# A change to a kernel

A Trainium2 kernel in raw Bass. Each change is traced through the code before it is run; then its result is given, and at the end why.

## The inputs

From the reference program:

~~~python
D_MODEL = 1024
BATCH = 1
SEQ = 512
DEPTH = 1
DEC_BATCH = 8
DEC_SEQ = 8
PAST_LEN = 4096
PAGE_SIZE = 128
EPS = 1e-6
D_FF = ((8 * D_MODEL // 3 + 127) // 128) * 128
GLA_WIDTH = D_MODEL // 2
GLA_HEADS = 4
GLA_DV = GLA_WIDTH // GLA_HEADS
GLA_DK = GLA_DV // 2
GLA_QK_WIDTH = GLA_HEADS * GLA_DK
GLA_GATE_RANK = 16
GLA_TAU = 16.0
GLA_CHUNK = 16
S5_WIDTH = D_MODEL - GLA_WIDTH
S5_P = 16
S5_GROUPS = S5_WIDTH // S5_P
S5_N = 64
S5_DT_MIN = 0.001
S5_DT_MAX = 0.1
MIX_WIDTH = GLA_WIDTH + S5_WIDTH
CROSS_HEADS = 4
CROSS_DH = D_MODEL // CROSS_HEADS
MEM_LEN = 256
IN_SIZES = (GLA_QK_WIDTH, GLA_QK_WIDTH, GLA_WIDTH, GLA_GATE_RANK, GLA_WIDTH, S5_WIDTH)
IN_WIDTH = sum(IN_SIZES)
SPLIT_POINTS = tuple(int(s) for s in np.cumsum(IN_SIZES)[:-1])
kernel_name = "hymba_gla_s5_macaron_decode_step"
~~~

The reference program's inputs, by name, type and shape:

~~~text
x_prompt: float32 [1, 512, 1024]
x_sample: float32 [8, 8, 1024]
state_gla: float32 [1, 8, 4, 64, 128]
state_s5_re: float32 [1, 8, 32, 64]
state_s5_im: float32 [1, 8, 32, 64]
cache_mem_k: float32 [1, 8, 256, 4, 256]
cache_mem_v: float32 [1, 8, 256, 4, 256]
mem_prompt: float32 [1, 256, 1024]
g_ffn1: float32 [1, 1024]
w_ffn1_gu: float32 [1, 1024, 5632]
w_ffn1_down: float32 [1, 2816, 1024]
g_mix: float32 [1, 1024]
w_in: float32 [1, 1024, 2064]
w_gla_gate: float32 [1, 16, 256]
b_gla_gate: float32 [1, 256]
g_gla_out: float32 [1, 128]
s5_lambda_re: float32 [1, 32, 64]
s5_lambda_im: float32 [1, 32, 64]
s5_log_dt: float32 [1, 32]
s5_b_re: float32 [1, 32, 64, 16]
s5_b_im: float32 [1, 32, 64, 16]
s5_c_re: float32 [1, 32, 16, 64]
s5_c_im: float32 [1, 32, 16, 64]
s5_d: float32 [1, 32, 16]
s5_w_glu: float32 [1, 32, 16, 16]
s5_b_glu: float32 [1, 32, 16]
w_out: float32 [1, 1024, 1024]
g_cross: float32 [1, 1024]
g_mem: float32 [1, 1024]
w_cq: float32 [1, 1024, 1024]
w_ckv: float32 [1, 1024, 2048]
w_co: float32 [1, 1024, 1024]
g_ffn2: float32 [1, 1024]
w_ffn2_gu: float32 [1, 1024, 5632]
w_ffn2_down: float32 [1, 2816, 1024]
g_final: float32 [1024]
~~~

## The kernel

This version passes the check below. Parts that the changes do not touch are left out, as marked.

~~~python
import math
from contextlib import ExitStack
import concourse.bass as bass
from concourse import mybir
F32 = mybir.dt.float32
F32R = mybir.dt.float32r
I32 = mybir.dt.int32
ALU = mybir.AluOpType
ACT = mybir.ActivationFunctionType
AX = mybir.AxisListType.X
P = 128
D = 1024
KD = D // P
TP, NB, BT = 512, 8, 8
TS = NB * BT
T = TP + TS
TH = T // 2
NT = (T + P - 1) // P
# ... lines 19 to 32 left out
CD = 256
# ... lines 34 to 42 left out
def hymba_kernel(nc, A, O, consts):
    with ExitStack() as ctx:
# ... lines 45 to 50 left out
        def S(name):
            if name not in sems:
                sems[name] = ctx.enter_context(nc.semaphore(name))
            return sems[name]
# ... lines 55 to 65 left out
        xh = sb("xh", [P, KD, T], F32R)
        xl = sb("xl", [P, KD, T], F32R)
# ... lines 68 to 82 left out
        MM = AR[:, 16 * T:16 * T + MW]
# ... lines 84 to 122 left out
        QM = view(MM, 9168, 2, NB, TS)
# ... lines 124 to 166 left out
        KVN = view(MM, 4096, 2, 2 * D)
        VT = view(MM, 2048, 2, D)
        V_BANK = ((0, 2), (1, 2))
        mh = view(ARr, 8 * T, KD, M)
        ml = view(ARr, 0, KD, M)
        mnat = view(MM, 2048, 2, D)
        msq = view(MM, 0, D)
        mdiag = view(MM, 1024, 2, P)
        qT = PR[:, 0:8, :]
        PT = view(AR, 8 * T, H, 2, TP)
        KB = [view(Hs, 2048 * i, 2, D) for i in range(4)]
        KB += [view(Xs, 4096, 2, D), view(Xs, 6144, 2, D), KB[0], KB[1]]
        VB = [KB[2], KB[3], KB[4], KB[5], view(MM, 0, 2, D), view(MM, 2048, 2, D), view(AR, 2048, 2, D), KB[4]]
        KBT = [[view(Hs, 8192, 2, M), view(Hs, 8704, 2, M), view(AR, 8704, 2, M), view(MM, 10240, 2, M)],
               [view(Xs, 2048 + 512 * i, 2, M) for i in range(4)]]
        pp = view(Xs, 0, H, M)
        att = view(Xs, 1024, 16)
        os = view(Xs, 1040, 2, M)
        attd = view(Xs, 1552, 16)
        ppd = view(Xs, 8192, 2, M)
        qz = view(MM, 8192, KD, NB, 4 * BT)
        PTz = view(AR, 0, 2, H, NB, 4 * BT)
        ROWS = dict(prompt=(1, 2, 4, 5), decode=(3, 6))
        EXPS = dict(prompt=(4, 8, 13, 17), decode=(9, 18))
        TURNS = dict(prompt=(1, 2, 3, 5), decode=(4, 6))
        HK, PLAIN = KD // 2, {(1, 0): 4, (2, 0): 2, (1, 2): FGROUPS[2]}
        xg = view(MM, 7168, HK, T)
        tok_h, tok_l = view(ARr, 0, HK, 4, TH), view(ARr, 8 * T, HK, 4, TH)
        tok_hf, tok_f = tok_h.bitcast(F32), view(AR, 8 * T, HK, 4, TH)
        kept = [view(acc, 0, 2, TH), view(cst, C_SCAN + 15 * G, 2, TH)]
        sum3 = view(MM, 10240, HK, P)
        sums124 = bank(4, 3, HK * P)
        e1, e2, e4, e5 = (sq[:, i // 2, i % 2 * TH:i % 2 * TH + TH] for i in range(4))
        A11, A12, S1, S2, S4, A22, S3 = range(7)
        def operand(v, j, low):
            if j >= A22:
                return (xl if low else xh)[:, 0:HK, TH + P * (j - A22):TH + P * (j - A22 + 1)]
            return view(ARr, 16 * T + 1024 * (5 * (v % 2) + j) + 512 * low, HK, P)
        def operands(v, j, n, low):
# ... lines 206 to 212 stand in the diff
        xdiag = sq[:, 0, :]
        xin = view(MM, 0, NT, D)
        row_means, roots, row_tmp = mst[:, 6:6 + NT], mst[:, 12:12 + NT], mst[:, 18:18 + NT]
        groups = []
        def add(kind, src, nblk, K, row0, cols, **kw):
            n0 = sum(g["n"] for g in groups)
            at = cols
            if len(cols) == 3:
                c0, c1, step = cols
                at = [(i // 2) * step + (c0, c1)[i % 2] for i in range(nblk)]
            groups.append(dict(kind=kind, src=src, n=nblk, K=K, row0=row0, at=at, n0=n0, **kw))
        def ffn(which):
            f0 = 0
            for i, nf in enumerate(FGROUPS):
                add("gu", A[f"w_ffn{which}_gu"], 2 * nf, KD, 0, (f0 * P, F + f0 * P, P), f0=f0 + (which - 1) * FT,
                    seven=2 * PLAIN.get((which, i), 0))
                add("down", A[f"w_ffn{which}_down"], KD, nf, f0 * P, (0, P, 2 * P),
                    norm=(1 if which == 1 else 4) if i == 2 else None, half=True)
                f0 += nf
        ffn(1)
        add("proj", A["w_in"], 8, KD, 0, [D + RANK + (4 + i) * P for i in range(4)] + [i * P for i in range(4)])
        add("proj", A["w_in"], 8, KD, 0, [(4 + i) * P for i in range(4)] + [D + RANK + i * P for i in range(4)])
        add("kv", A["w_ckv"], 16, KD, 0, (0, P, 2 * P))
        add("down", A["w_out"], KD, KD, 0, (0, P, 2 * P), norm=2, half=False)
        add("q", A["w_cq"], KD, KD, 0, (0, P, 2 * P))
        add("down", A["w_co"], KD, KD, 0, (0, P, 2 * P), norm=3, half=False)
        ffn(2)
        W_IN, KV, W_OUT, W_Q, W_O, FFN2 = 6, 8, 9, 10, 11, 12
        blocks = [(g, i) for g in groups for i in range(g["n"])]
        sevens = {n for n, (g, i) in enumerate(blocks) if i >= g.get("seven", g["n"])}
        units = [n for n in sorted(sevens) if blocks[n][1] % 2 == 0]
        seven_groups = [g for g in groups if g["kind"] == "gu" and g["seven"] < g["n"]]
        FIRST_UNIT = [0]
        for g in seven_groups:
            FIRST_UNIT.append(FIRST_UNIT[-1] + (g["n"] - g["seven"]) // 2)
        FIRST_FFN2 = FIRST_UNIT[2]
        SECOND = (1, FIRST_FFN2 + 1)
        def seq(n):
            return sum(1 for m in range(n) if m not in sevens)
        def last_unit(v):
            return min(x for x in FIRST_UNIT if x > v) - 1
        def after(v):
            return v + 1 if v + 1 not in FIRST_UNIT else None
# ... lines 256 to 264 left out
        s_x = S("s_x")
# ... lines 266 to 297 left out
        def _(e):
            def load_x(k):
                e.dma_start(xin[:, 0:4, k * P:(k + 2) * P],
                            A["x_prompt"][0, :, k * P:(k + 2) * P].rearrange("(n p) d -> p n d", p=P)).then_inc(kb_in[k // 2], 16)
            def parameters(i):
                with nc.allow_non_contiguous_dma(reason="16-column rows of w_in, small parameters"):
                    if i == 1:
                        for a in range(2):
                            e.dma_start(nat2[0:G, 0, a * 64:(a + 1) * 64], A["s5_lambda_re"][0]).then_inc(S("d_s5"), 16)
                            e.dma_start(nat2[0:G, 1, a * 64:(a + 1) * 64], A["s5_lambda_im"][0]).then_inc(S("d_s5"), 16)
                        e.dma_start(sm[:, 0, :], A["s5_log_dt"].broadcast_to([P, G])).then_inc(S("d_s5"), 16)
                    if 2 <= i <= 3:
                        a = i - 2
                        part = A[("s5_b_re", "s5_b_im")[a]][0].rearrange("g n p -> n g p")
                        e.dma_start(bU[64 * a:64 * a + 64], part).then_inc(S("d_s5"), 16)
                        e.dma_start(bV[64 * (1 - a):64 * (1 - a) + 64], part).then_inc(S("d_s5"), 16)
                        e.dma_start(nat[:, :, 64 * a:64 * a + 64],
                                    A[("s5_c_re", "s5_c_im")[a]][0].rearrange("(j g) p n -> (g p) j n", j=4)).then_inc(S("d_s5"), 16)
                    if i == 4:
                        e.dma_start(dd, A["s5_d"][0].rearrange("g p -> p g")).then_inc(S("d_s5"), 16)
                        for a, nm in enumerate(("state_s5_re", "state_s5_im")):
                            part = A[nm][0].rearrange("(j b) g n -> (b g) j n", j=2)
                            e.dma_start(x0n[:, :, 64 * a:64 * a + 64], part).then_inc(S("x0n_in"), 16)
                            e.dma_start(x0sn[:, :, 64 * (1 - a):64 * (1 - a) + 64], part).then_inc(S("x0n_in"), 16)
                    if i == 5:
                        e.dma_start(wzg, A["w_in"][0, :, D:D + RANK].rearrange("(k p) r -> p k r", p=P)).then_inc(S("wzg_in"), 16)
                        e.wait_ge(s_const, 6)
                        for c in range(4):
                            e.dma_start(wgate[GATE_ROWS[c]:GATE_ROWS[c] + RANK, :], A["w_gla_gate"][0]).then_inc(S("d_gla"), 16)
                        e.dma_start(bgate, A["b_gla_gate"][0].rearrange("(f p) -> p f", p=P)).then_inc(S("d_gla"), 16)
                        e.dma_start(ggla, A["g_gla_out"][0].rearrange("(p a) -> p a", a=1)).then_inc(S("d_gla"), 16)
                        e.dma_start(bglu, A["s5_b_glu"][0].rearrange("(j g) p -> (g p) j", j=4)).then_inc(S("glu_in"), 16)
            def load(n):
# ... lines 331 to 338 left out
                if g["kind"] == "kv" and i >= KD:
                    c, p = divmod(i - KD, 4)
                    e.dma_start(raw[:, n % 4, :].rearrange("p (k n) -> p k n", k=2),
                                g["src"][0, 2 * p * P:2 * (p + 1) * P, D + 512 * c:D + 512 * (c + 1)].rearrange("(k p) n -> p k n", p=P)
# ... lines 343 to 348 left out
            e.dma_start(gnat[0:KD, :], A["g_ffn1"][0].rearrange("(k p) -> k p", p=P)).then_inc(S("g_first"), 16)
# ... lines 350 to 355 left out
            def load_masks():
                e.dma_start(cst[:, C_MASK:C_BATCH], consts[:, C_MASK:C_BATCH]).then_inc(S("cst_in"), 16)
                for a in (0, TS):
                    e.dma_start(cst[a:a + TS, C_BATCH:C_END], consts[0:TS, C_BATCH:C_END]).then_inc(S("cst_in"), 16)
            def load_cache(n):
                if n >= 4:
                    e.wait_ge(kb_in[n % 4], 16 * (n // 4 + 1))
                kv_src = A["cache_mem_k" if n < NB else "cache_mem_v"][0, n % NB]
                e.dma_start((KB + VB)[n], kv_src.rearrange("(j p) h d -> p j (h d)", p=P)).then_inc(kb_in[n % 4], 16)
            for n in range(4, groups[W_O]["n0"] + 4):
# ... lines 366 to 384 left out
                if n == groups[KV]["n0"] + 5:
                    e.wait_ge(mm_done, seq(groups[KV]["n0"]) + 2)
                    for f in range(2):
                        e.dma_start(S0[:, f, :, :], A["state_gla"][0, :, 2 * f:2 * f + 2].rearrange("b q d e -> (q d) b e")).then_inc(S("s0_in"), 16)
# ... lines 389 to 415 left out
            for m, j in enumerate(LEAVE):
                e.wait_ge(S("yo_d"), m + 1)
                e.wait_ge(S("yo_a"), m + 1)
                if j < 4:
                    e.dma_start(O["y_p"][0, j * P:(j + 1) * P, :], yo[:, j, :]).then_inc(y_out, 16)
                else:
                    e.dma_start(O["y_s"].rearrange("b t d -> (b t) d"), yo[0:TS, 4, :]).then_inc(y_out, 16)
            e.wait_ge(y_out, 16 * NT)
        @block.gpsimd
        def _(e):
            e.memset(mean_d[:], 1.0 / D).then_inc(s_const, 1)
# ... lines 427 to 536 left out
            def s5_tables():
# ... lines 538 to 558 left out
                for w in (1, 2, 4, 8, 16, 32):
                    ng = min(G, 512 // w)
                    for gg in (slice(g, g + ng) for g in range(0, G, ng)):
# ... lines 562 to 566 left out
            def plain_lows(i):
                for v in range(FIRST_UNIT[i], FIRST_UNIT[i + 1]):
# ... lines 569 to 618 left out
        def _(e):
# ... lines 620 to 629 left out
                    k = i
                    if ready:
                        e.wait_ge(ready[0], ready[1] + i + 1)
                    for wi, (w, x) in enumerate(((wh, xa), (wh, xb), (wl, xa))):
                        for j in range(parts):
                            last = mm(bank(b0 + j, width), w[:, par, k * P:(k + 1) * P],
                                      x[:, k, j * width:(j + 1) * width],
                                      start=(i == 0 and wi == 0), stop=(i == K - 1 and wi == 2))
                    if inside and i == inside[1]:
                        inside[0]()
                    if each:
                        each(i)
                last.then_inc(mm_done, 1)
            def dense_group(gi, xa, xb, ready=None, in_first=None, **kw):
                g = groups[gi]
                first = 0
                if ready or in_first:
                    first = 2
                    dense(g["n0"], 0, g["K"], xa, xb, ready=ready, inside=in_first and (in_first, KD - 3), **kw)
                    dense(g["n0"] + 1, 1, g["K"], xa, xb, **kw)
                for i in range(first, g["n"]):
                    dense(g["n0"] + i, i % 2, g["K"], xa, xb, **kw)
            def mean_squares(src, mean, b):
                mm(bank(b, 512), mean[:], src[:, 0:512])
                return mm(bank(b + 1, T - 512), mean[:], src[:, 512:T])
            def rms(m):
                if m == 1:
                    e.wait_ge(S("win_a"), 4)
                    e.wait_ge(S("s5_v"), 4)
                e.wait_ge(acc_ready, 8 * m)
                mean_squares(acc, mean_d, 4).then_inc(ss, 1)
            def spread_roots():
                for j in range(NT):
                    w = min(P, T - j * P)
                    e.wait_ge(S("xdiag_ok"), j + 1)
                    last = mm(bank(4, w, at=j * P), mean_d[0:w, :], xdiag[0:w, j * P:j * P + w])
                last.then_inc(ss, 1)
            e.wait_ge(S("mem_in"), 16)
            e.wait_ge(s_const, 5)
            e.wait_ge(S("g_first"), 16)
            e.transpose(bank(1, KD), gnat[0:KD, :], ident[0:KD, 0:KD]).then_inc(S("lam_mm"), 1)
            e.wait_ge(s_x, 16)
            def turn_x(k):
                e.wait_ge(kb_in[k // 2], 16)
                if k >= 3:
                    e.wait_ge(x_ev[(k - 3) % 2], (k - 3) // 2 + 1)
                for j in range(NT):
                    w = min(P, T - j * P)
                    last = e.transpose(bank(2 + 2 * (k % 3), w, at=j * P), xin[0:w, j, k * P:(k + 1) * P],
                                       ident[0:w, 0:w])
                last.then_inc(S("x_tr"), 1)
            def turn_next(i):
                if i + 4 < KD:
                    turn_x(i + 4)
            for k in range(4):
                turn_x(k)
            def parameters_turn():
                e.wait_ge(S("d_s5"), 16 * 5)
                e.wait_ge(s_load, 5 * 16)
                e.wait_ge(ps_free, 5)
                e.transpose(bank(7, 6 * KD), gnat, ident[0:6 * KD, 0:6 * KD])
                e.transpose(bank(4, G), nat2[0:G, 0, :], ident[0:G, 0:G])
                e.transpose(bank(4, G, at=G), nat2[0:G, 1, :], ident[0:G, 0:G]).then_inc(S("lam_mm"), 1)
            def s5_turn():
                e.wait_ge(S("d_s5"), 16 * 12)
                for j in range(4):
                    last = e.transpose(bank(5, P, at=j * P), nat[:, j, :], ident)
                last.then_inc(S("pe_points"), 1)
                e.wait_ge(S("x0n_in"), 64)
                for j in range(2):
                    e.transpose(bank(6, P, at=j * P), x0n[:, j, :], ident)
                    last = e.transpose(bank(6, P, at=256 + j * P), x0sn[:, j, :], ident)
                last.then_inc(S("pe_points"), 1)
            def s5_matrices():
                e.wait_ge(S("s5_mat"), 24)
                for r in range(8):
                    if r >= 2:
                        e.wait_ge(S(("win_a", "s5_v")[r % 2]), r // 2)
                    for j in range(4):
                        last = e.transpose(bank(4 + r % 2, P, at=j * P), WT[:, 4 * r + j, :, :].rearrange("p s q -> p (s q)"), ident)
                    last.then_inc(S("win_mm"), 1)
                    if r == 1:
                        for i in range(8):
                            for q in range(4):
                                g = 8 * q + i
                                last = mm(PS[32 * q:32 * q + P5, 6 + i // 4, (i % 4) * P:(i % 4 + 1) * P], Bb[:, g, :],
                                          CA[:, g, 0:L5, :].rearrange("p j q -> p (j q)"), skip_group_check=True)
                        last.then_inc(S("pe_points"), 1)
            def product(v, j, b, x_h, x_l, begins=True):
                for k in range(HK):
                    for wi, (low, x) in enumerate(((0, x_h), (0, x_l), (1, x_h))):
                        last = mm(bank(b, TH), operand(v, j, low)[:, k, :], x[:, k, :], start=begins and k == 0 and wi == 0,
                                  stop=k == HK - 1 and wi == 2, skip_group_check=True)
                last.then_inc(S("pr_done"), 1)
            def unit(v):
                n, first, U = units[v], v in FIRST_UNIT, u_bank(v)
                lo, hi, lo_t, hi_t = slice(0, HK), slice(HK, KD), slice(0, TH), slice(TH, T)
                base = HK if v >= FIRST_FFN2 else 0
                e.wait_ge(S("lo_a"), 2 * v + 1)
                if v == 0:
                    e.wait_ge(S("prep_in"), 4)
                if first:
                    e.wait_ge(ps_free, seq(n) + 1)
# ... lines 733 to 738 stand in the diff
                if v:
# ... lines 740 to 746 stand in the diff
                e.wait_ge(S("e_ok"), 4 * v + 2)
                product(v, S4, 2, xh[:, hi, hi_t], xl[:, hi, hi_t], begins=False)
                e.wait_ge(S("lo_a"), 2 * v + 2)
                product(v, A22, 3, tok_h[:, :, 3, :], tok_l[:, :, 3, :])
                e.wait_ge(S("e_ok"), 4 * v + 3)
                e.wait_ge(S("lo_s"), 2 * v + 2)
                product(v, S3, U, tok_h[:, :, 1, :], tok_l[:, :, 1, :], begins=False)
            def seven_group(i, within=None, each=None):
                for v in range(FIRST_UNIT[i], FIRST_UNIT[i + 1]):
                    unit(v)
                gi = groups.index(seven_groups[i]) + 1
                for b in range(KD):
                    if b == 0:
                        e.wait_ge(S("c_ok"), 2 * v + 1)
                    elif b == 1:
                        e.wait_ge(S("e_ok"), 4 * v + 4)
                    dense(groups[gi]["n0"] + b, b % 2, groups[gi]["K"], yh, yl, ready=(hid_lo, groups[gi - 1]["f0"]) if b == 0 else None,
                          each=each if b == KD - 1 else None)
                    if within and b == 3:
                        within()
            dense(0, 0, KD, xh, xl, ready=(x_lo, 0), each=turn_next)
            e.wait_ge(x_ev[0], 4)
            e.wait_ge(x_ev[1], 4)
            dense(1, 1, KD, xh, xl)
            dense(2, 0, KD, xh, xl, inside=(spread_roots, 0), ahead=True)
            dense(3, 1, KD, xh, xl)
            parameters_turn()
            for n in range(4, 8):
                dense(n, n % 2, KD, xh, xl)
            seven_group(0)
            seven_group(1, within=s5_turn)
            e.wait_ge(S("kept_ok"), 6)
            dense_group(4, xh, xl)
            dense_group(5, yh, yl, ready=(hid_lo, groups[4]["f0"]))
            s5_matrices()
            def gate_rank(k0):
                if k0 == 0:
                    e.wait_ge(S("dve_points"), POINT["wzg_ok"])
# ... lines 785 to 857 left out
            def turn_v(j):
# ... lines 859 to 864 left out
                for hd in range(H):
                    if j < 4:
                        last = e.transpose(bank(6 + j % 2, P, at=hd * P), PR[:, 8 + hd, j * P:(j + 1) * P], ident)
                    else:
                        a = (hd % 2) * TS
                        last = mm(PS[a:a + TS, 6 + j % 2, hd // 2 * P:(hd // 2 + 1) * P], PR[:, 8 + hd, TP:T], ident)
# ... lines 871 to 917 left out
            for b in range(16):
                dense(n0 + b, b % 2, KD, xh, xl, ready=(x_lo, 8) if b == 0 else None,
# ... lines 920 to 923 left out
            def level(r):
# ... lines 925 to 943 left out
                if r <= 3:
                    if r >= 2:
                        e.wait_ge(S("lev_ok"), level_count(r - 2) + 3)
                    for f in range(2):
                        for hd, a in heads(f):
                            last = mm(PS[a:a + TS, 1 + 2 * (r % 2), f * CH:(f + 1) * CH], KS[a:a + DK, f, TP:T], qq[a:a + DK, f, TP:T])
                    last.then_inc(S("lev_mm"), 1)
            def turn_k():
                e.wait_ge(S("lev_g"), 12)
                e.wait_ge(S("lev_ok"), level_count(5) + 2)
                for j in range(NT):
                    if j == 4:
                        e.wait_ge(S("ktok_ok"), 1)
                    for f in range(2):
                        if j < 4:
                            last = e.transpose(bank(TURN_K[j], P, at=f * P), KS[:, f, j * P:(j + 1) * P], ident)
                        else:
                            for hd, a in heads(f):
                                last = mm(PS[a:a + TS, 6, f * DK:(f + 1) * DK], KS[a:a + DK, f, TP:T],
# ... lines 963 to 989 left out
            def decode_outputs():
                e.wait_ge(S("st_ok"), NCH)
                for f in range(2):
                    for hd, a in heads(f):
                        mm(PS[a:a + TS, 3, f * DV:(f + 1) * DV], SCs[a:a + TS, f, :], vtok[a:a + TS, 4, f * DV:(f + 1) * DV],
# ... lines 995 to 997 left out
                for b in range(NB):
                    for f in range(2):
                        for hd, a in heads(f):
                            last = mm(PS[a:a + TS, 3, f * DV:(f + 1) * DV], QM[a:a + DK, f, b, :], S0[a:a + DK, f, b, :],
# ... lines 1002 to 1028 left out
            def sample_products():
                e.wait_ge(S("kem_ok"), 1)
                for f in range(2):
                    for b in range(NB):
                        for hd, a in heads(f):
                            last = mm(PS[a:a + DK, 4 + 2 * f + b // 4, (b % 4) * DV:(b % 4 + 1) * DV],
                                      kem[a:a + TS, b, f, :], vtok[a:a + TS, 4, f * DV:(f + 1) * DV])
# ... lines 1036 to 1112 left out
            dense(n0, 0, KD, xh, xl, ready=(x_lo, 16), inside=(lambda: rms(2), KD - 3))
            dense(n0 + 1, 1, KD, xh, xl)
            e.wait_ge(ps_free, seq(n0) + 3)
            for i in range(2, groups[W_Q]["n"]):
                dense(n0 + i, i % 2, KD, xh, xl, each=turn_kv if i == 2 else None)
# ... lines 1118 to 1135 left out
            def prompt_values(f):
# ... lines 1137 to 1141 left out
                for j in range(2):
                    last = mm(bank(4 + f % 2, TP), KVN[:, j, D + f * P:D + (f + 1) * P], PT[:, f // 2, j, :],
# ... lines 1144 to 1227 left out
            prompt_values(7)
            e.wait_ge(S("pvs_lo"), 2)
            dense_group(W_O, yh, yl, ready=(S("pv_lo"), 0))
            def turn_out(j, k0, k1):
                w = min(P, T - j * P)
                for k in range(k0, k1):
                    e.wait_ge(S("yy_ok") if k < KD - 1 else S("yy_v"), k + 1 if k < KD - 1 else 1)
                    last = e.transpose(bank(YB[j], P, at=k * P, rows=w), yy[:, k, j * P:j * P + w], ident)
                return last
            def turn_last(i):
                if i == 0:
                    e.wait_ge(ss, 4)
                    e.wait_ge(r_ready, 4)
                turn_out(4, i, i + 1)
                turn_out(1, i, i + 1)
                if i == 2:
                    e.wait_ge(ps_free, seq(len(blocks)) + 1)
                if i >= 2:
                    turn_out(2, i - 2, i - 1)
            n0 = groups[FFN2]["n0"]
            dense(n0, 0, KD, xh, xl, ready=(x_lo, 24), inside=(lambda: rms(3), KD - 3))
            for b in range(1, 4):
                dense(n0 + b, b % 2, KD, xh, xl)
            seven_group(2)
            seven_group(3)
            seven_group(4, each=turn_last)
            e.wait_ge(acc_ready, 8 * 3 + KD - 1)
            for j in range(NT):
                mm(bank(1, 1, at=j), acc[:, j * P:(j + 1) * P], mean_d[:, 0:1], start=j == 0, stop=False, skip_group_check=True)
            for j in (4, 1):
                turn_out(j, KD - 2, KD - 1)
            e.wait_ge(ps_free, seq(len(blocks)) + 2)
            turn_out(3, 0, 2)
            e.wait_ge(sq_ready, 8 * 3 + KD)
            for j in range(NT):
                w = min(P, T - j * P)
                last = mm(bank(1, 1, at=j, rows=w), sq[:, 1, j * P:j * P + w], mean_d[:, 0:1], start=False, stop=True, skip_group_check=True)
# ... lines 1265 to 1275 stand in the diff
            mark = Mark(e)
            def conv(n):
                if n >= len(blocks) or n in sevens:
                    return
                K = blocks[n][0]["K"]
                e.wait_ge(raw_in[n % 4], 16 * (n // 4 + 1))
                e.wait_ge(mm_done, seq(n) + 1)
                e.activation(wh[:, n % 2, 0:K * P], raw[:, n % 4, 0:K * P], ACT.Copy).then_inc(w_hi, 1)
            def group(gi, body, hook=None):
                g = groups[gi]
                for i in range(g["n"]):
                    n = g["n0"] + i
                    if hook and i == 0 and gi:
                        hook()
                    if n != 1:
                        conv(n + 2)
                    if n == 0:
                        hook()
                        conv(3)
                    body(i // 2, n, i % 2)
            def norm_in(m, i, par):
                k = i * 2 + par
                if 8 * (m - 1) + k > 1:
                    e.wait_ge(acc_ready, 8 * (m - 1) + k - 1)
                if m == 1 and k == 0:
                    e.wait_ge(S("prep_in"), 10)
                if m < 4:
                    e.activation(chunk(xh, k), chunk(h, k), ACT.Copy,
                                 scale=gains[:, gain_of[m], bass.ds(k, 1)]).then_inc(x_hi, 1)
                e.activation(sq[:, par, :], chunk(h, k), ACT.Square).then_inc(sq_ready, 1)
                if m == 4 and k < KD - 1:
                    e.activation(chunk(yy, k), chunk(h, k), ACT.Copy,
                                 scale=gains[:, G_FINAL, bass.ds(k, 1)]).then_inc(S("yy_ok"), 1)
            def rms(m):
                e.wait_ge(ss, m + 1)
                mark(e.activation(R[:], bank(4, T), ACT.Ln, bias=eps[:]), "act_own")
                e.activation(R[:], R[:], ACT.Exp, scale=-0.5).then_inc(rt, 1)
            def high_gate(v):
                e.wait_ge(raw_in[units[v] % 4], 16 * (units[v] // 4 + 1))
                if v >= 2:
                    e.wait_ge(S("pr_done"), 7 * v - 11)
                e.activation(operands(v, A11, 2, 0), raw[:, units[v] % 4, :].rearrange("p (s x) -> p s x", s=2),
                             ACT.Copy).then_inc(S("hi_ok"), 1)
            def high_sums(v):
                e.wait_ge(S("sum_ok"), 4 * v + (3 if v in SECOND else 4))
                if v >= 2:
                    e.wait_ge(S("pr_done"), 7 * v - 9)
                e.activation(operands(v, S1, 3, 0), sums124, ACT.Copy).then_inc(S("hi_ok"), 1)
            def high_last(v):
                n = units[v] + 1
                e.wait_ge(S("sum_ok"), 4 * v + (4 if v in SECOND else 3))
                if v:
                    e.wait_ge(S("pr_done"), 7 * v)
                if v in (0, FIRST_FFN2):
                    e.wait_ge(mm_done, seq(n) + 2)
                e.activation(operand(v, S3, 0), sum3, ACT.Copy).then_inc(S("hi_ok"), 1)
                e.wait_ge(raw_in[n % 4], 16 * (n // 4 + 1))
                e.activation(operand(v, A22, 0), raw[:, n % 4, 512:1024].rearrange("p (k n) -> p k n", k=HK),
                             ACT.Copy).then_inc(S("hi_ok"), 1)
            def gained(k, which):
                e.activation(xg[:, k, :], h[:, k, :], ACT.Copy, scale=gains[:, which, k:k + 1]).then_inc(S("xg_ok"), 1)
            def tokens_high(k, base=0):
                kk = k % HK
                if k < HK:
                    e.wait_ge(S("t_sum"), base + kk + 1)
                    e.activation(tok_h[:, kk, 0, :], tok_f[:, kk, 0, :], ACT.Copy).then_inc(S("t_hi"), 1)
                else:
                    e.wait_ge(S("t_sum"), base + HK + 3 * kk + 3)
                    e.activation(tok_h[:, kk, 1:4, :], tok_f[:, kk, 1:4, :], ACT.Copy).then_inc(S("t_hi"), 1)
            def keep(v, done, out, b, **kw):
                e.wait_ge(S("pr_done"), 7 * v + done)
                e.activation(out, bank(b, TH), ACT.Copy, **kw).then_inc(S("e_ok"), 1)
            def unit(v):
                high_last(v)
                if v:
                    e.wait_ge(S("c_ok"), 2 * v - 1)
                keep(v, 1, e1, u_bank(v))
# ... lines 1353 to 1359 stand in the diff
                    hidden_high(v - 1)
                keep(v, 6, e4, 3)
                e.wait_ge(g_scaled, before(v) + 1)
                e.wait_ge(hid, before(v))
                e.activation(act[:], gs[:], ACT.Silu).then_inc(g_act, 1)
            def hidden_high(v):
                e.wait_ge(hid, before(v) + 1)
                e.activation(yh[:, tile_of(v), :], us[:], ACT.Copy).then_inc(hid_hi, 1)
            def hidden(i, n, par, g):
                if par == 0:
                    e.wait_ge(g_scaled, i + (g["f0"] + 1))
                    e.activation(act[:], gs[:], ACT.Silu).then_inc(g_act, 1)
                else:
                    e.wait_ge(hid, i + (g["f0"] + 1))
                    e.activation(chunk(yh, i), us[:], ACT.Copy).then_inc(hid_hi, 1)
            def second_half_high():
                e.wait_ge(S("kept_ok"), 2)
                for i in range(2):
                    e.activation(xh[:, 2 * i:2 * i + 2, TH:T], kept[i], ACT.Copy).then_inc(S("kept_ok"), 1)
            def seven_group(i):
                for v in range(FIRST_UNIT[i], FIRST_UNIT[i + 1]):
                    unit(v)
                hidden_high(v)
                g = groups[groups.index(seven_groups[i]) + 1]
                for b in range(KD):
                    n = g["n0"] + b
                    if b < KD - 2 or i in (1, 4):
                        conv(n + 2)
                    if i in (0, 2, 3):
                        if b == KD - 3:
                            high_gate(v + 1)
                        elif b == KD - 2:
                            high_sums(v + 1)
                    if i == 1 and b == 2:
                        second_half_high()
                    if i == 4:
                        if b == KD - 1:
                            mark(e.activation(mst[:, 5:6], eps[:], ACT.Sqrt), "act_own")
                        e.wait_ge(ps_free, seq(n) + 3)
                        norm_in(4, b // 2, b % 2)
            def row_squares(j):
                w = min(P, T - j * P)
                mark(e.activation(xsq[0:w, :], xin[0:w, j, :], ACT.Square, accum_out=mst[0:w, j:j + 1]), "xsq_ok")
            def first_norm(m):
                if m:
                    rms(m)
                    return
                for j in (3, 4):
# ... lines 1408 to 1414 stand in the diff
                if i == 0:
                    continue
                g = A[name] if name == "g_final" else A[name][0]
                e.dma_start(gnat[KD * i:KD * i + KD, :], g.rearrange("(k p) -> k p", p=P)).then_inc(s_load, 16)
            e.wait_ge(S("prep_in"), 1)
            for k in range(KD):
                xt = bank(2 + 2 * (k % 3), T)
                e.wait_ge(S("x_tr"), k + 1)
                e.activation(xh[:, k, :], xt, ACT.Copy, scale=gains[:, G_FFN1, k:k + 1]).then_inc(x_hi, 1)
                if k % 2 == 0:
                    e.activation(h[:, k, :], xt, ACT.Copy).then_inc(x_ev[0], 1)
                if k == 0:
                    conv(0)
                if k == 6:
                    conv(1)
            for i in range(4):
                e.wait_ge(kb_in[i], 16)
            e.wait_ge(s_x, 16)
            mark(e.activation(mst[:, 5:6], eps[:], ACT.Sqrt), "act_own")
            for j in range(3):
                row_squares(j)
            conv(2)
            first_norm(0)
            conv(3)
            for k in range(HK):
                gained(k, G_FFN1)
            e.wait_ge(S("xg_ok"), HK)
            for i in range(2):
                e.activation(kept[i], xg[:, 2 * i:2 * i + 2, TH:T], ACT.Copy).then_inc(S("kept_ok"), 1)
            hidden(0, 0, 0, groups[0])
            for k in range(HK):
                tokens_high(k)
            hidden(0, 1, 1, groups[0])
            conv(4)
            tokens_high(4)
            hidden(1, 2, 0, groups[0])
            conv(5)
            tokens_high(5)
            hidden(1, 3, 1, groups[0])
            conv(6)
            tokens_high(6)
            hidden(2, 4, 0, groups[0])
            conv(7)
            tokens_high(7)
            hidden(2, 5, 1, groups[0])
            high_gate(0)
            hidden(3, 6, 0, groups[0])
            high_sums(0)
            hidden(3, 7, 1, groups[0])
            e.wait_ge(S("t_lo"), HK)
            e.wait_ge(S("lam_mm"), 2)
            seven_group(0)
            seven_group(1)
            group(4, lambda i, n, par: hidden(i, n, par, groups[4]))
            def norm1(i, n, par):
                e.wait_ge(ps_free, seq(n) + 3)
                norm_in(1, i, par)
            group(5, norm1)
# ... lines 1473 to 1483 left out
            def swap(half):
                gg = slice(16 * half, 16 * half + 16)
# ... lines 1486 to 1492 left out
            def beside(b):
# ... lines 1494 to 1508 left out
                elif b == 8:
                    with nc.allow_non_contiguous_dma(reason="16 columns a row"):
                        e.wait_ge(S("tt_zero"), 2)
                        for gi in range(8):
                            e.dma_start(wglu[16 * gi:16 * gi + 16, :, 16 * gi:16 * gi + 16],
                                        A["s5_w_glu"][0].rearrange("(j g) p q -> g p j q", j=4)[gi]).then_inc(S("glu_in"), 16)
                    swap(0)
                    swap(1)
                elif b == 9:
# ... lines 1518 to 1522 left out
                    mark(e.activation(zt, zt, ACT.Exp, scale=-1.0), "act_own")
# ... lines 1524 to 1528 left out
                elif b == 12:
                    e.wait_ge(S("y_mm"), 8)
                    e.dma_start(mnat, A["mem_prompt"][0].rearrange("(j p) d -> p j d", p=P)).then_inc(S("mem_in"), 16)
# ... lines 1532 to 1541 left out
                    e.activation(mst[:, 2:4], mst[:, 0:2], ACT.Sqrt, bias=eps[:], scale=1.0 / D).then_inc(S("mrt"), 1)
# ... lines 1543 to 1556 left out
                elif b == 14:
                    for q in range(KD):
                        e.wait_ge(S("memt_mm"), q + 1)
                        e.activation(mh[:, q, :], bank(4 + q % 4, M), ACT.Copy, scale=gains[:, G_MEM, q:q + 1]).then_inc(S("memx_hi"), 1)
                        if q == 3:
                            e.wait_ge(S("mix_ok"), 4)
                            e.activation(zb, zt, ACT.Exp, scale=1.0 / TAU).then_inc(S("a_ok"), 1)
# ... lines 1564 to 1573 left out
            def gated(i):
# ... lines 1575 to 1580 left out
                elif i == 8:
                    e.wait_ge(S("ktok_ok"), NT)
                    for b in range(NB):
                        last = e.activation(kem[:, b, :, :], ktok[:, 4, 0:P].rearrange("p (f k) -> p f k", f=2), ACT.Copy, scale=batch_rows[:, b:b + 1])
                    last.then_inc(S("kem_ok"), 1)
                elif i == 11:
                    for m, B in enumerate((4, 0, 2, 1, 3)):
                        part = slice(4 * B, min(4 * B + 4, 18))
# ... lines 1589 to 1639 left out
            def keep_memory(i, n, par):
                if n == groups[W_Q]["n0"]:
                    for j in range(2):
                        e.activation(KVN[:, j, D:2 * D], VT[:, j, :], ACT.Copy).then_inc(S("v_nat"), 1)
                if n == groups[W_Q]["n0"] + 3:
                    e.wait_ge(S("nat_ok"), 4)
                    e.wait_ge(S("v_nat"), 2)
                    for j in range(2):
                        for a, nm in enumerate(("mem_k", "mem_v")):
                            e.dma_start(O[nm][0, 0, j * P:(j + 1) * P].rearrange("m h d -> m (h d)"),
                                        KVN[:, j, a * D:(a + 1) * D]).then_inc(kv_out, 16)
            group(W_Q, keep_memory, hook=lambda: rms(2))
            def softmax(r):
# ... lines 1653 to 1655 left out
                for hd in range(H):
                    e.activation(pp[:, hd, :], bank(0, H, M)[:, hd, :], ACT.Exp, bias=att[:, 4 + hd:5 + hd],
                                 scale=CD ** -0.5, accum_out=att[:, 8 + hd:9 + hd]).then_inc(S("exp_ok"), 1)
            def softmax_decode(c):
                e.wait_ge(S("mx_ok"), ROWS["decode"][c])
                e.activation(ppd[:, c, :], bank(7, M, at=c * M), ACT.Exp, bias=attd[:, 4 + c:5 + c],
                             scale=CD ** -0.5, accum_out=attd[:, 8 + c:9 + c]).then_inc(S("exp_ok"), 1)
# ... lines 1663 to 1729 left out
            for m, j in enumerate(LEAVE):
                w = min(P, T - j * P)
                e.wait_ge(S("y_tr"), m + 1)
                e.activation(yo[0:w, j, D // 2:D], bank(YB[j] + 1, D // 2, rows=w), ACT.Copy, scale=yst[0:w, 0, j:j + 1]).then_inc(S("yo_a"), 1)
# ... lines 1734 to 1736 left out
        def _(e):
# ... lines 1738 to 1772 left out
            def norm_in(m, i, par):
                k = i * 2 + par
                if m < 4:
                    e.wait_ge(x_hi, i * 2 + (8 * m + par + 1))
                    STT(chunk(xl, k), chunk(h, k), gains[:, gain_of[m], bass.ds(k, 1)], chunk(xh, k).bitcast(F32),
# ... lines 1778 to 1785 left out
            def rms(m):
                if m == 0:
                    e.wait_ge(S("xsq_ok"), NT)
                    own(TSC(row_means, mst[:, 0:NT], 1.0 / D, None, ALU.mult))
                    e.wait_ge(rt, 1)
                    inverse(roots, row_means, row_tmp, "dve_own")
                    for j in range(NT):
                        w = min(P, T - j * P)
                        TSC(xdiag[0:w, j * P:j * P + w], ident[0:w, 0:w], roots[0:w, j:j + 1], float(D), ALU.mult, ALU.mult).then_inc(S("xdiag_ok"), 1)
# ... lines 1795 to 1858 left out
            def finish(v):
                e.wait_ge(S("pr_done"), 7 * v + 7)
                e.wait_ge(S("e_ok"), 4 * v + 4)
                TTT(two(us[:]), two(sq[:, 1, :]), bank(u_bank(v), TH)[:, None, :].broadcast_to([P, 2, TH]), ALU.subtract).then_inc(S("c_ok"), 1)
                e.wait_ge(S("c_ok"), 2 * v + 2)
# ... lines 1864 to 1871 left out
            def unit(v):
                nxt, going = after(v), v not in FIRST_UNIT
# ... lines 1874 to 1895 left out
                TTT(two(gs[:]), two(sq[:, 0, :]), halves(1), ALU.add).then_inc(S("c_ok"), 1)
                e.wait_ge(S("c_ok"), 2 * v + 1)
# ... lines 1898 to 1908 left out
            def second_half_low():
                e.wait_ge(S("kept_ok"), 4)
                for i in range(2):
                    TTT(xl[:, 2 * i:2 * i + 2, TH:T], kept[i], xh[:, 2 * i:2 * i + 2, TH:T].bitcast(F32), ALU.subtract).then_inc(S("kept_ok"), 1)
# ... lines 1913 to 1917 left out
            def seven_group(i, within=None):
                for v in range(FIRST_UNIT[i], FIRST_UNIT[i + 1]):
# ... lines 1920 to 1952 left out
            def matrix_step(o):
                out, U, V, p_r, p_i, n = ((WT, Bb, BV, prr, pir, L5), (CA, cU, cV, pr, pi, L5 + 1))[o // 12]
                gg = slice(8 * (o // 3 % 4), 8 * (o // 3 % 4) + 8)
# ... lines 1956 to 1998 left out
            for k in range(KD):
# ... lines 2000 to 2003 left out
                STT(xl[:, k, :], h[:, k, :] if k % 2 == 0 else xt, gains[:, G_FFN1, k:k + 1], xh[:, k, :].bitcast(F32),
# ... lines 2005 to 2058 left out
            def rotate(r):
                n = min(G, 7 * r + 7) - 7 * r
                gg = slice(7 * r, 7 * r + n)
# ... lines 2062 to 2068 left out
            def rotate_back(half):
                gg = slice(16 * half, 16 * half + 16)
# ... lines 2071 to 2080 left out
            def beside(b):
# ... lines 2082 to 2116 left out
                elif b == 12:
# ... lines 2118 to 2124 left out
                    own(TSC(mst[:, 0:2], mst[:, 0:2], 1.0 / D, None, ALU.mult))
# ... lines 2126 to 2192 left out
            def part_of(B):
                return slice(4 * B, min(4 * B + 4, 18))
# ... lines 2195 to 2211 left out
            def gated_outputs(hh):
                if hh == 0:
                    e.wait_ge(S("rs_ok"), H)
                    e.wait_ge(S("ot_mm"), 1)
                    STT(og[:, :, TP:T], bank(2, H, TS), ggla[:, 0:1], PR[:, 12:16, TP:T], ALU.mult, ALU.mult).then_inc(S("og_ok"), 1)
# ... lines 2217 to 2222 left out
            def gated(i):
# ... lines 2224 to 2229 left out
                if i == 4:
                    for f in range(2):
                        diagonal = QM[:, f, :, :].rearrange("p b t -> p (b t)")
                        last = CP(bass.AP(diagonal.tensor, diagonal.offset, [diagonal.ap[0], [TS + BT, NB], [1, BT]]),
# ... lines 2234 to 2324 left out
            def decode_low(c):
                e.wait_ge(S("pvs_hi"), c + 1)
                tt = slice(TP + 32 * c, TP + 32 * c + 32)
# ... lines 2328 to 2399 left out
            for m, j in enumerate(LEAVE):
                w = min(P, T - j * P)
                e.wait_ge(S("y_tr"), m + 1)
                mark(TSC(yo[0:w, j, 0:D // 2], bank(YB[j], D // 2, rows=w), yst[0:w, 0, j:j + 1], None, ALU.mult), "yo_d")
_INS = ["x_prompt", "x_sample", "state_gla", "state_s5_re", "state_s5_im", "cache_mem_k", "cache_mem_v", "mem_prompt",
# ... lines 2405 to 2407 left out
_OUTS = [("y_p", (1, TP, D)), ("y_s", (NB, BT, D)), ("gla_p", (1, 1, H, DK, DV)), ("s5_re_p", (1, 1, G, N5)),
# ... lines 2409 to 2422 left out
def kernel(**inputs):
# ... lines 2424 to 2428 left out
    arrays, A, O = {}, {}, {}
    for name in _INS:
        a = _np.ascontiguousarray(inputs[name])
        arrays[f"in_{name}"] = a
        A[name] = nc.dram_tensor(f"in_{name}", a.shape, _mybir.dt.from_np(a.dtype), kind="ExternalInput").ap()
# ... lines 2434 to 2436 left out
    for name, shape in _OUTS:
        O[name] = nc.dram_tensor(f"out_{name}", shape, _mybir.dt.float32, kind="ExternalOutput").ap()
    hymba_kernel(nc, A, O, consts)
    r = _run(nc, [arrays], core_ids=[0])
    return tuple(r.results[0][f"out_{name}"] for name, _ in _OUTS)
~~~

## The check

Each version is built for the chip and then run in the instruction-level simulator with its race detector on. The run must end, and the outputs must be finite and agree with the reference within bounds. A version can fail by a data race, a semaphore race, a deadlock, NaN or inf, wrong values, a read of memory that it has not written, or a refusal by the build. The simulator fills memory that was never written with NaN and refuses most reads of bytes that still belong to an earlier tile.

## Change 1, to the kernel above

~~~diff
--- before.py
+++ after.py
@@ -206,7 +206,7 @@
             return view(ARr, 16 * T + 1024 * (5 * (v % 2) + j), n, 1024)[:, :, 512 * low:512 * low + 512]
         yy = PR[:, 0:8, :]
         YB = (4, 6, 0, 2, 4)
-        LEAVE = (1, 3, 4, 2, 0)
+        LEAVE = (1, 3, 2, 4, 0)
         yo = view(MM, 0, NT, D)
         yst = view(MM, NT * D, 3, NT)
         xsq = gua.rearrange("p i t -> p (i t)")[:, 0:D]
@@ -733,6 +733,10 @@
                 if v >= 2:
                     e.wait_ge(S("c_ok"), 2 * v - 2)
                 product(v, A11, U, xh[:, lo, lo_t], xl[:, lo, lo_t])
+                if first:
+                    if v:
+                        e.wait_ge(S("c_ok"), 2 * v - 1)
+                    product(v, A12, 1, xh[:, hi, lo_t], xl[:, hi, lo_t])
                 e.wait_ge(S("lo_s"), 2 * v + 1)
                 if first:
                     e.wait_ge(ps_free, seq(n) + 2)
@@ -740,7 +744,8 @@
                     e.wait_ge(S("c_ok"), 2 * v - 1)
                 e.wait_ge(S("t1_lo"), base + HK)
                 product(v, S1, 2, tok_h[:, :, 0, :], tok_l[:, :, 0, :])
-                product(v, A12, 1, xh[:, hi, lo_t], xl[:, hi, lo_t])
+                if not first:
+                    product(v, A12, 1, xh[:, hi, lo_t], xl[:, hi, lo_t])
                 e.wait_ge(S("t_lo"), base + HK)
                 e.wait_ge(S("e_ok"), 4 * v + 1)
                 product(v, S2, U, tok_h[:, :, 2, :], tok_l[:, :, 2, :], begins=False)
@@ -1265,11 +1270,11 @@
             last.then_inc(ss, 1)
             turn_out(1, KD - 1, KD).then_inc(S("y_tr"), 1)
             turn_out(3, 2, KD).then_inc(S("y_tr"), 1)
-            turn_out(4, KD - 1, KD).then_inc(S("y_tr"), 1)
+            turn_out(4, KD - 1, KD)
             e.wait_ge(S("yst_ok"), 1)
-            turn_out(2, KD // 2, KD).then_inc(S("y_tr"), 1)
-            e.wait_ge(S("yo_d"), 3)
-            e.wait_ge(S("yo_a"), 3)
+            turn_out(2, KD // 2, KD).then_inc(S("y_tr"), 2)
+            e.wait_ge(S("yo_d"), 4)
+            e.wait_ge(S("yo_a"), 4)
             turn_out(0, 0, KD).then_inc(S("y_tr"), 1)
         @block.scalar
         def _(e):
@@ -1353,7 +1358,7 @@
                 high_gate(after(v)) if after(v) else conv(units[v] + 2)
                 if v:
                     e.wait_ge(S("c_ok"), 2 * v)
-                keep(v, 2, e5, 2, scale=-1.0)
+                keep(v, 3 if v in FIRST_UNIT else 2, e5, 2, scale=-1.0)
                 high_sums(after(v)) if after(v) else conv(units[v] + 3)
                 keep(v, 4, e2, u_bank(v))
                 if v not in FIRST_UNIT:
@@ -1408,7 +1413,8 @@
                     row_squares(j)
                 e.activation(roots, mst[:, 0:NT], ACT.Sqrt, bias=eps[:], scale=1.0 / D).then_inc(rt, 1)
             e.dma_start(ident, consts[:, C_ID:C_ID + P]).then_inc(S("mem_in"), 16)
-            e.dma_start(xin[0:TS, 4, :], A["x_sample"].rearrange("b t d -> (b t) d")).then_inc(s_x, 16)
+            for c in (slice(0, 2 * P), slice(2 * P, D)):
+                e.dma_start(xin[0:TS, 4, c], A["x_sample"].rearrange("b t d -> (b t) d")[:, c]).then_inc(s_x, 16)
             e.wait_ge(s_const, 5)
             mark(e.activation(mst[:, 5:6], eps[:], ACT.Copy), "act_own")
             for i, name in enumerate(("g_ffn1", "g_mix", "g_cross", "g_ffn2", "g_final", "g_mem")):
~~~

### Trace

1. The hunks in order.
   - `LEAVE` goes from `(1, 3, 4, 2, 0)` to `(1, 3, 2, 4, 0)`. Output tile order on sync, scalar and vector; semaphores `y_tr`, `yo_d`, `yo_a`; banks from `YB`.
   - PE `unit`: for `first` units, `product(v, A12, 1, ...)` moves before the `lo_s` wait, with its own `c_ok` wait. Bank 1, `pr_done`.
   - PE `unit`: the old place of A12 is kept for the other units.
   - PE tail: the `y_tr` increment of tile 4 is dropped, tile 2 gives 2, and the waits before tile 0 become 4.
   - ACT `unit`: `keep(v, 3 if v in FIRST_UNIT else 2, e5, 2, ...)`. Bank 2, `pr_done`, `e_ok`.
   - ACT start: the load of `xin[0:TS, 4, :]` becomes two DMAs, columns 0:256 and 256:1024, each `.then_inc(s_x, 16)`.

2. Tail tiles. `y_tr` is 1 after tile 1, 2 after tile 3, and jumps to 4 after tile 2. Readers wait `m + 1`: m=0 is tile 1 at 1, m=1 is tile 3 at 2, m=2 is tile 2 at 3, m=3 is tile 4 at 4, m=4 is tile 0 at 5. Does 3 or 4 prove that tile 4 is in PSUM? Its last transpose stands before the last ones of tile 2 on PE, and the Trainium skill's tensor engine page says MATMULs start and complete in program order. The last transpose of tile 2 therefore completes after it. The total is 1+1+2+1 = 5, so no reader starves. The skill's overview gives compute semaphore steps as 1; it does not name a refusal of a step of 2, so some doubt stays there.

3. Bank reuse in the tail. `YB = (4, 6, 0, 2, 4)` puts tile 0 and tile 4 both on banks 4 and 5. Can tile 0 overwrite tile 4 too early? PE waits for `yo_d` 4 and `yo_a` 4, and the fourth entry of the new `LEAVE` is tile 4. Both halves have been read by then. Had the wait stayed at 3, tile 4 would have been exposed; it did not. The second half of tile 2 still follows `yst_ok`, which guards the sums in bank 1. The sync loop uses the same `LEAVE` and counts, so its stores match.

4. The moved product. In a `first` unit the `pr_done` order is now A11=1, A12=2, S1=3, S2=4, S4=5, A22=6, S3=7. In another unit it remains A11, S1, A12, S2, S4, A22, S3. `e5` copies bank 2, which S1 writes: count 3 in a first unit, 2 otherwise. That agrees with the altered `keep`. The `keep` counts 1, 4 and 6 belong to positions that did not move.

5. Other readers of `pr_done`. `high_gate` waits `7 * v - 11`, which is 7(v-2)+3; A11 and A12 of unit v-2 are both done there in either order. `high_sums` waits 7(v-2)+5, which covers S1, S2 and S4. The vector lines that form `gs` from `halves(1)` are partly left out (1874 to 1895), so their exact wait is not visible; a count of 3 would cover A12 in both orders.

6. Is bank 1 free for the earlier A12? For v>0 the added wait `c_ok >= 2 * v - 1` is the increment of `TTT(two(gs[:]), ..., halves(1), ...)` of unit v-1, since that gives 2(v-1)+1. Dense blocks in between use `ps_free`; `unit` waits `seq(n) + 1` before A11, and only later `seq(n) + 2`. Whether bank 1 belongs to the buffer freed by the first of these depends on `b0`, whose assignment is in left-out lines 620 to 629. No fault is shown. The operand: `high_gate` writes A11 and A12 in one activation (`operands(v, A11, 2, 0)`), and `lo_a >= 2 * v + 1` stands before both products; the body of the low halves is left out. `xh[:, hi, lo_t]` was read by dense blocks before each first unit of a half, so it is written. No cycle appears: the added wait needs only the previous unit's vector work, and the down group between already waits for that unit's `c_ok`.

7. The split load. The writers are now
   `for c in (slice(0, 2 * P), slice(2 * P, D)):` with `e.dma_start(xin[0:TS, 4, c], ...).then_inc(s_x, 16)`.
   The final value of `s_x` from these is 32. Nothing on the ACT queue waits between the two: both are issued back to back. The printed waits are `e.wait_ge(s_x, 16)` on PE before `turn_x`, and `e.wait_ge(s_x, 16)` on ACT before `row_squares`. Neither is altered by the diff.

8. Does 16 mean that the first DMA has landed? The skill's DMA page says a DMA's engines each post +1 as they finish, that two DMAs in flight on one semaphore can fill each other's count, and that DMAs on one queue are not ordered in completion. With 64 rows each DMA may use 16 engines, so 10 increments of the first and 6 of the second can make 16. The wait can be met by different increments. Contrast the printed `load_cache`, which waits on `kb_in[n % 4]` before it issues the next DMA on that semaphore, so its counts are distinct.

9. What passes behind the wait? PE runs `turn_x(0)`: `xin[0:64, 4, 0:128]`, from the first DMA. `turn_x(2)` reads columns 256:384 and `turn_x(3)` 384:512, both from the second. Inside `turn_x` the waits are `kb_in[k // 2]` and `x_ev`; `kb_in` is raised by `load_x`, which writes `xin[:, 0:4, ...]`, the prompt rows only. Does anything bring `s_x` to 32 before k=2? The four `turn_x` calls follow the wait directly, with nothing in between. Even if the first DMA always landed first, the columns from 256 on would be read beside the write.

10. ACT meets the same count: `row_squares(4)` in `first_norm(0)` squares all 1024 columns after `s_x >= 16`. Its four `kb_in` waits again cover prompt rows only. Its reads of `bank(2 + ...)` come through `x_tr`, which PE raises after the unproven reads, so they add no order to the second DMA.

11. Weighing. The tail and the reordered product hold on the printed lines. The `s_x` wait is certain on every schedule: two unordered DMAs each give 16 and the reader asks for 16. The first place met is the wait itself on PE, a semaphore race; the unordered read of columns 256 and up in `turn_x(2)` would follow as a data race, and is the next most likely report. The forecast is failure by the semaphore race.

Verdict before the run: it fails with a semaphore race (chance of passing: 4 in 100).

### Result

The version failed with a semaphore race.

~~~text
SemaphoreRace: PE (I-1480) waits for semaphore $106 s_x >= 16, which can be met by Activation (I-11885) (incremented it to 16) and also by Activation (I-11886) (incremented it to 32): on hardware the wait may pass after either.
~~~

## Trying a fix

Steps 7 to 10 found it: I-11885 and I-11886 are the two `xin` loads, raising $106 `s_x` to 16 and 32, and I-1480 is the PE wait. Each piece needs its own semaphore; PE needs the second from `turn_x(2)` on, ACT before `row_squares`.

~~~diff
--- before.py
+++ after.py
@@ -672,4 +672,6 @@
             def turn_x(k):
                 e.wait_ge(kb_in[k // 2], 16)
+                if k == 2:
+                    e.wait_ge(S("x_rest"), 16)
                 if k >= 3:
                     e.wait_ge(x_ev[(k - 3) % 2], (k - 3) // 2 + 1)
@@ -1414,6 +1416,6 @@
                 e.activation(roots, mst[:, 0:NT], ACT.Sqrt, bias=eps[:], scale=1.0 / D).then_inc(rt, 1)
             e.dma_start(ident, consts[:, C_ID:C_ID + P]).then_inc(S("mem_in"), 16)
-            for c in (slice(0, 2 * P), slice(2 * P, D)):
-                e.dma_start(xin[0:TS, 4, c], A["x_sample"].rearrange("b t d -> (b t) d")[:, c]).then_inc(s_x, 16)
+            for c, landed in ((slice(0, 2 * P), s_x), (slice(2 * P, D), S("x_rest"))):
+                e.dma_start(xin[0:TS, 4, c], A["x_sample"].rearrange("b t d -> (b t) d")[:, c]).then_inc(landed, 16)
             e.wait_ge(s_const, 5)
             mark(e.activation(mst[:, 5:6], eps[:], ACT.Copy), "act_own")
@@ -1437,4 +1439,5 @@
                 e.wait_ge(kb_in[i], 16)
             e.wait_ge(s_x, 16)
+            e.wait_ge(S("x_rest"), 16)
             mark(e.activation(mst[:, 5:6], eps[:], ACT.Sqrt), "act_own")
             for j in range(3):
~~~

Each semaphore now has one DMA, so 16 proves its piece. `turn_x(0)` and `turn_x(1)` read columns 0:256 only; the wait at `k == 2` covers every later turn, and ACT waits for both pieces. The load waits for nothing on PE, so no cycle arises. Risks are one more semaphore, a left-out reader of `s_x`, and a fault hidden in the reordered products or the tail. A pass is likely. Chance of passing: 84 in 100.

The patched version passed the check.

The run confirms separate semaphores and bears out the forecast; the patched version was not run on a chip. The patch cures the fault. The waits still let `turn_x(0)` and `turn_x(1)` go ahead of the second load, as the split allows, and no part of the change is given up. The pass also closes, for the simulator, the try's doubt about a left-out reader of `s_x`.

## Why change 1 failed

The deciding rule comes from the DMA page as well as the message: on a semaphore shared by two DMAs in flight, a count below their sum does not tell which of them has landed, since their increments may fill each other's count and one queue does not order their completion. Before the change, a single load added 16, so both waits for 16 covered all of its columns.

A chip can be harmed too: by the DMA page the wait may pass with part of either load missing, and `turn_x` could then transpose stale bytes (not run).

The trace in hindsight. Step 8 decided it: neither load is ordered before the other, so 16 can be made up from both, "10 increments of the first and 6 of the second"; the checker reports the coarser form, either whole DMA.

Step 11 holds: "certain on every schedule: two unordered DMAs each give 16" is said of the semaphore race, and the data race in `turn_x(2)`, which it gave only as the next most likely report, was not reported.

Step 6 left bank 1 open because `b0` is in left-out lines, and step 5 left a vector wait open. The patched version passed with the reordered product and the tail unaltered, so those doubts and that of step 2 about an increment of 2 close for the simulator.

To carry over. When one DMA is split into two on the same semaphore, recheck every wait on it: the old count no longer tells which load landed, so give each load its own semaphore, have readers wait for the total, or issue the second load only after a wait for the first, as `load_cache` does with its loads.
